# A change to a kernel

A Trainium2 kernel in raw Bass. Each change is traced through the code before it is run; then its result is given, and at the end why.

## The inputs

From the reference program:

~~~python
D_MODEL = 1024
BATCH = 1
SEQ = 256
DEPTH = 1
CHUNK = 64
Q_BLOCK = 128
DSA_HEADS = 8
DSA_HEAD_DIM = D_MODEL // DSA_HEADS
IDX_HEADS = 8
IDX_DIM = 64
IDX_TOPK_MAX = 256
GLA_HEADS = 4
GLA_DK = D_MODEL // 2 // GLA_HEADS
GLA_DV = D_MODEL // GLA_HEADS
GATE_RANK = 16
GATE_TAU = 16.0
N_EXPERTS = 32
TOP_K = 4
D_FF = D_MODEL
SWIGLU_LIMIT = 7.0
SWIGLU_ALPHA = 1.702
EXPERT_BLOCK = 128
EPS = 1e-6
IN_SIZES = (DSA_HEADS * DSA_HEAD_DIM, DSA_HEADS * DSA_HEAD_DIM, DSA_HEADS * DSA_HEAD_DIM,
            IDX_HEADS * IDX_DIM, IDX_DIM, IDX_HEADS,
            GLA_HEADS * GLA_DK, GLA_HEADS * GLA_DK, GLA_HEADS * GLA_DV, GLA_HEADS * GLA_DV,
            GATE_RANK, D_MODEL, D_MODEL)
IN_WIDTH = sum(IN_SIZES)
kernel_name = 'hybrid_dsa_gla_moe_adaln_block'
_drawn_inputs = setup_inputs
def setup_inputs(seed: int = 0) -> dict:
    key = jax.random.key(seed)
    ks = jax.random.split(key, 24)
    D = D_MODEL
    def nrm(k, shape, scale):
        return jax.random.normal(k, shape, jnp.float32) * scale
    return {
        'x': nrm(ks[0], (BATCH, SEQ, D), 1.0),
        'c': nrm(ks[1], (BATCH, D), 1.0),
        'w_ada': nrm(ks[2], (DEPTH, D, 6 * D), D ** -0.5),
        'b_ada': nrm(ks[3], (DEPTH, 6 * D), 0.02),
        'norm1_g': 1.0 + nrm(ks[4], (DEPTH, D), 0.02),
        'w_in': nrm(ks[5], (DEPTH, D, IN_WIDTH), D ** -0.5),
        'w_gate_lr': nrm(ks[6], (DEPTH, GATE_RANK, GLA_HEADS * GLA_DK), GATE_RANK ** -0.5),
        'b_gate': nrm(ks[7], (DEPTH, GLA_HEADS * GLA_DK), 0.1),
        'gla_norm_g': 1.0 + nrm(ks[8], (DEPTH, GLA_DV), 0.02),
        'w_branch_a': nrm(ks[9], (DEPTH, DSA_HEADS * DSA_HEAD_DIM, D), (DSA_HEADS * DSA_HEAD_DIM) ** -0.5),
        'w_branch_b': nrm(ks[10], (DEPTH, GLA_HEADS * GLA_DV, D), (GLA_HEADS * GLA_DV) ** -0.5),
        'w_out': nrm(ks[11], (DEPTH, D, D), D ** -0.5),
        'norm2_g': 1.0 + nrm(ks[12], (DEPTH, D), 0.02),
        'router_w': nrm(ks[13], (DEPTH, D, N_EXPERTS), D ** -0.5),
        'router_b': nrm(ks[14], (DEPTH, N_EXPERTS), 0.01),
        'w_gate_up': nrm(ks[15], (DEPTH, N_EXPERTS, D, 2 * D_FF), D ** -0.5),
        'b_gate_up': nrm(ks[16], (DEPTH, N_EXPERTS, 2 * D_FF), 0.02),
        'w_down': nrm(ks[17], (DEPTH, N_EXPERTS, D_FF, D), D_FF ** -0.5),
        'b_down': nrm(ks[18], (DEPTH, N_EXPERTS, D), 0.02),
        'final_g': 1.0 + nrm(ks[19], (D,), 0.02),
    }
def setup_inputs(seed=0):
    import zlib
    import numpy as np
    out = dict(_drawn_inputs(seed))
    spreads = {}
    factors = {'gla_norm_g': 3.889,
     'b_gate_up': 6.732,
     'b_down': 8.0,
     'final_g': 7.897,
     'router_b': 3.764}
    for name, (base, spread) in spreads.items():
        noise = np.random.default_rng([zlib.crc32(name.encode()), seed]).standard_normal(out[name].shape)
        drawn = base * np.exp(spread * noise) if base else spread * noise
        out[name] = __import__('jax').numpy.asarray(drawn.astype(out[name].dtype))
    for name, factor in factors.items():
        out[name] = (out[name] * factor).astype(out[name].dtype)
    return out
~~~

## The kernel

This version passes the check below. Parts that the changes do not touch are left out, as marked.

~~~python
import itertools
import math
from contextlib import ExitStack
import concourse.bass as bass
from concourse import mybir
F32 = mybir.dt.float32
I32 = mybir.dt.int32
BF16 = mybir.dt.bfloat16
ALU = mybir.AluOpType
ACT = mybir.ActivationFunctionType
AX = mybir.AxisListType
ds = bass.ds
P = 128
CHUNK = 64
EPS = 1e-6
IDX_DIM = 64
GATE_TAU = 16.0
TOP_K = 4
LIMIT = 7.0
ALPHA = 1.702
GATE_MOST = LIMIT / (1.0 + math.exp(-ALPHA * LIMIT))
HIDDEN = -1.0e30
GONE = -3.0e38
PAD = -2.0e38
SLOTS = 64
PLAN = (
# ... lines 27 to 44 left out
NUMBER = {name: n for n, (name, _) in enumerate(PLAN)}
TAKER = dict(PLAN)
FIRST = ["ada0", "ada1", "ada2", "colA", "xT0", "xT2", "ada3", "colB", "xT1", "xT3"]
TAKEN = [(name, TAKER[name]) for name in FIRST] + PLAN[10:]
OUT_COUNT = {name: 1 + sum(1 for _, w in TAKEN[:n] if w == who) for n, (name, who) in enumerate(TAKEN)}
PIECES = (
# ... lines 51 to 58 left out
PIECE_NO = {(kind, c): n for n, (kind, c, _) in enumerate(PIECES)}
def hybrid_block(nc, x, c, w_ada, b_ada, norm1_g, w_in, w_gate_lr, b_gate, gla_norm_g, w_branch_a, w_branch_b, w_out,
                 norm2_g, router_w, router_b, w_gate_up, b_gate_up, w_down, b_down, final_g, out):
    _, T, D = x.shape
    TT, KT = T // P, D // P
    H = D // P
    IH = 8
    GH = 4
    DV = D // GH
    NCH = T // CHUNK
    RANK = w_gate_lr.shape[1]
    E = w_gate_up.shape[1]
    MAXB = E + T * TOP_K // SLOTS
# ... lines 72 to 78 left out
    def columns(w, a, n):
        return w[0, :, a:a + n].rearrange("(k p) n -> p k n", p=P)
    def piece_source(kind, i):
        w = {"ada": w_ada, "wa": w_branch_a, "wb": w_branch_b, "wo": w_out}.get(kind, w_in)
        return columns(w, col.get(kind, 0) + 512 * i, 512)
    with ExitStack() as ctx:
        KB = 1024
        base = 16512
        def sb(name, at_kb, shape, dt=F32):
            return nc.alloc_sbuf_tensor_at(name, shape, dt, offset=base + int(at_kb * KB))
        def sem(name):
            return ctx.enter_context(nc.semaphore(name))
        piece = [sb(f"piece{i}", 16 * i, [P, KT, 512]) for i in range(NP2)]
        gu_slot = [sb(f"gu_slot{j}", 8 * j, [P, 2048]) for j in range(8)]
        dn_slot = [sb(f"dn_slot{j}", 64 + 8 * j, [P, 2, D]) for j in range(4)]
        bd = sb("bd", 96, [E, D])
        bias3 = sb("bias3", 100, [3 * E, 2 * D], BF16)
        vb = sb("vb", 64, [P, TT, D])
        G = sb("G", 72, [P, GH * T])
# ... lines 98 to 101 left out
        S = [None, sb("S1", 72, [P, GH * DV]), sb("S2", 84, [P, GH * DV]), sb("S3", 92, [P, GH * DV])]
# ... lines 103 to 106 left out
        AT = sb("AT", 96, [P, 512])
        qiT = sb("qiT", 98, [P, IH // 2, T])
        kiT = sb("kiT", 102, [P, T])
        xs = sb("xs", 104, [P, TT, D])
# ... lines 111 to 136 left out
        gt2 = sb("gt2", 180, [P, D])
# ... lines 138 to 143 left out
        fgb = sb("fgb", 190, [P, D])
        ident = sb("ident", 194, [P, P])
# ... lines 146 to 148 left out
        before = sb("before", 195.5, [P, P])
# ... lines 150 to 154 left out
        def small(name, shape, dt=F32):
            n = 1
            for s in shape[1:]:
                n *= s
            t = sb(name, m_at[0], shape, dt)
            m_at[0] += (n * 4 + 31) // 32 * 32 / KB
            assert base + m_at[0] * KB <= 229368
            return t
# ... lines 163 to 176 left out
        sq = small("sq", [P, 8])
        sqe = small("sqe", [P, 8])
        root = small("root", [P, 8])
        rs = small("rs", [P, 8])
# ... lines 181 to 214 left out
        param_rows = sb("param_rows", 144, [4 * KT + GH, P])
        rowt = sb("rowt", 176, [P, TT, 512])
        xg = sb("xg", 128, [P, 4, P])
        gx = sb("gx", 130, [P, 512])
        gcl = sb("gcl", 132, [P, 512])
        sig = sb("sig", 134, [P, 512])
        ucl = sb("ucl", 136, [P, 512])
        act_t = sb("act_t", 138, [P, 512])
        actT = sb("actT", 140, [P, 4, P])
        ysb = sb("ysb", 142, [P, 512])
        sel = sb("sel", 144, [P, TT, SLOTS])
        selw = sb("selw", 144.5, [P, TT, 2, SLOTS])
        selwT = sb("selwT", 145.5, [P, T])
        wT = sb("wT", 147, [E, T])
        esel = sb("esel", 148, [3 * E, SLOTS], BF16)
        final = sb("final", 0, [P, TT, D])
        junk2 = sb("junk2", 132, [P, D])
        bank = [ctx.enter_context(nc.psum_tensor(f"bank{i}", [P, 512], F32)) for i in range(8)]
        sum_bank = [[bank[6], bank[7]], [bank[4], bank[5]]]
        tile_full = sem("tile_full")
        out_act = sem("out_act")
        out_dve = sem("out_dve")
        piece_in = [sem(f"piece_in{i}") for i in range(NP2)]
        x_in, wsm_in, wgl_in, late_in = (sem(n) for n in ("x_in", "wsm_in", "wgl_in", "late_in"))
        param_in, param_full, param_out = (sem(n) for n in ("param_in", "param_full", "param_out"))
        g2_in, fg_in, brow_in = sem("g2_in"), sem("fg_in"), sem("brow_in")
        modq_ready = sem("modq_ready")
        pool_step, dve_step, act_step = sem("pool_step"), sem("dve_step"), sem("act_step")
        consts_ready = sem("consts_ready")
        gain1_ready = sem("gain1_ready")
        csig_ready, silc_ready, xss_ready, xvar_ready, xroot_ready, xn_ready = (
            sem(n) for n in ("csig_ready", "silc_ready", "xss_ready", "xvar_ready", "xroot_ready", "xn_ready"))
        softp_ready, gsum_ready, gexp_ready, gdiff_ready, gdec_ready, kd_ready = (
            sem(n) for n in ("softp_ready", "gsum_ready", "gexp_ready", "gdiff_ready", "gdec_ready", "kd_ready"))
        rel_used, at_masked, s_ready = sem("rel_used"), sem("at_masked"), sem("s_ready")
        nmx_ready, exp_ready, prob_ready, gsig_ready = sem("nmx_ready"), sem("exp_ready"), sem("prob_ready"), sem("gsig_ready")
        oss_ready, ovar_ready, oroot_ready, yb_ready = (sem(n) for n in ("oss_ready", "ovar_ready", "oroot_ready", "yb_ready"))
# ... lines 252 to 256 left out
        gu_in = [sem(f"gu_in{j}") for j in range(8)]
        dn_in = [sem(f"dn_in{j}") for j in range(4)]
        bgu_in, bd_in = sem("bgu_in"), sem("bd_in")
        gu_used = [sem(f"gu_used{j}") for j in range(8)]
        dn_used = [sem(f"dn_used{j}") for j in range(3)]
# ... lines 262 to 268 left out
        actT_full, actT_out, y_full, y_out, sc_full, acc_out = (
            sem(n) for n in ("actT_full", "actT_out", "y_full", "y_out", "sc_full", "acc_out"))
        numbers_ready = sem("numbers_ready")
        iota_ready, add_done, last_full = sem("iota_ready"), sem("add_done"), sem("last_full")
        fss_ready, fvar_ready, froot_ready, fin_ready, stored = (
            sem(n) for n in ("fss_ready", "fvar_ready", "froot_ready", "fin_ready", "stored"))
        def tile(name):
            return bank[NUMBER[name] % 8]
        def wait_tile(eng, name):
            eng.wait_ge(tile_full, NUMBER[name] + 1)
        def wait_read(eng, name):
            if name.startswith("sum"):
                eng.wait_ge(modq_ready, int(name[3:]) + 1)
            else:
                wait_tile(eng, name)
        def wait_out(eng, name):
            eng.wait_ge(out_act if TAKER[name] == "A" else out_dve, OUT_COUNT[name])
        class Steps:
            def __init__(self, eng, own):
                self.eng, self.own, self.count, self.last = eng, own, {}, None
            def __call__(self, ins, signal=None):
                signal = signal or self.own
                ins.then_inc(signal, 1)
                self.count[signal.name] = self.count.get(signal.name, 0) + 1
                self.last = (signal, self.count[signal.name])
            def settle(self):
                self.eng.wait_ge(*self.last)
        block = ctx.enter_context(nc.Block())
        @block.sync
        def _(sp):
            def load_expert_piece(e, j):
                if j < 8:
                    sp.dma_start(gu_slot[j][:], w_gate_up[0, e, j * P:(j + 1) * P, :] if isinstance(e, int) else
                                 w_gate_up[0, ds(e, 1), j * P:(j + 1) * P, :].rearrange("a p n -> p (a n)")).then_inc(gu_in[j], 16)
                else:
                    i = j - 8
                    rows = slice(2 * i * P, 2 * (i + 1) * P)
                    sp.dma_start(dn_slot[i][:], w_down[0, e, rows, :].rearrange("(i p) n -> p i n", p=P) if isinstance(e, int) else
                                 w_down[0, ds(e, 1), rows, :].rearrange("a (i p) n -> p (a i) n", p=P)).then_inc(dn_in[i], 16)
            for n, (kind, i, last) in enumerate(PIECES):
                if n >= NP2:
                    wait_read(sp, PIECES[n - NP2][2])
                sp.dma_start(piece[n % NP2][:], piece_source(kind, i)).then_inc(piece_in[n % NP2], 16)
                if n == 3:
                    sp.dma_start(wsm[:, :, 0:96], columns(w_in, col["ki"], 96)).then_inc(wsm_in, 16)
                    sp.dma_start(wsm[:, :, 96:P], columns(w_in, col["lr"], 32)).then_inc(wsm_in, 16)
                if n == 4:
                    sp.dma_start(wgl[:], w_gate_lr[0]).then_inc(wgl_in, 16)
                if n == 7:
                    sp.dma_start(gng[:], gla_norm_g[0:1, :].to_broadcast([P, DV])).then_inc(late_in, 16)
                    sp.dma_start(wr[:], router_w[0].rearrange("(k p) n -> p k n", p=P)).then_inc(late_in, 16)
                    sp.dma_start(rb[:], router_b[0:1, :]).then_inc(late_in, 16)
                if kind in ("wa", "wb"):
                    wait_tile(sp, "o3")
                    load_expert_piece(0, 8 + 2 * (kind == "wb") + i)
            for j in range(8):
                user = [last for n, (_, _, last) in enumerate(PIECES) if n % NP2 == j // 2][-1]
                wait_read(sp, user)
                load_expert_piece(0, j)
            sp.wait_ge(tables_ready, 1)
            with sp.Fori(1, E) as e:
                free = sp.value_load(table_used[0:1, ds(e, 1)], min_val=1, max_val=MAXB + 1)
                for j in range(12):
                    here, used = (gu_in[j], gu_used[j]) if j < 8 else (dn_in[j - 8], (dn_used + [y_full])[j - 8])
                    sp.wait_ge(here, 16 * e)
                    sp.wait_ge(used, free)
                    load_expert_piece(e, j)
            for t in range(TT):
                sp.wait_ge(fin_ready, t + 1)
                sp.dma_start(out[0, t * P:(t + 1) * P, :], final[:, t, :]).then_inc(stored, 16)
            sp.wait_ge(stored, 16 * TT)
        @block.gpsimd
        def _(pool):
            step = Steps(pool, pool_step)
            step(nc.gpsimd.memset(ident[:], 0.0))
            step(nc.gpsimd.memset(ones[:], 1.0))
            step(nc.gpsimd.memset(inv32[:], 1.0 / 32))
            step(nc.gpsimd.memset(stack[:], 0.0))
            step(nc.gpsimd.iota(iota[:], [[1, SLOTS]], base=0, channel_multiplier=0, allow_small_or_imprecise_dtypes=True))
            step.settle()
            step(nc.gpsimd.affine_select(out=ident[:], in_=ident[:], compare_op=ALU.not_equal, fill=1.0, base=0,
                                         pattern=[[-1, P]], channel_multiplier=1))
            for q in range(4):
                v = stack[32 * q:32 * q + 32, :]
                step.settle()
                step(nc.gpsimd.affine_select(out=v, in_=v, compare_op=ALU.not_equal, fill=1.0, base=0,
                                             pattern=[[-1, 32]], channel_multiplier=1))
            step.settle()
            step(nc.gpsimd.affine_select(out=before[:], in_=ones[:], compare_op=ALU.is_gt, fill=0.0, base=0,
                                         pattern=[[1, P]], channel_multiplier=-1))
            step(nc.gpsimd.memset(reset[:], 1.0))
            step.settle()
            step(nc.gpsimd.memset(reset[:].rearrange("p (c i) -> p c i", i=CHUNK)[:, :, 0:1], 0.0), consts_ready)
            wait_out(pool, "AT")
            for half in range(2):
                v = AT[64 * half:64 * half + 64, :].rearrange("p (c i) -> p c i", i=CHUNK)
                step(nc.gpsimd.affine_select(out=v, in_=v, compare_op=ALU.is_ge, fill=0.0, base=0,
                                             pattern=[[0, 2 * GH], [1, CHUNK]], channel_multiplier=-1), at_masked)
            wait_tile(pool, "ya3")
            pool.dma_start(sc2g[:], norm2_g[0:1, :].to_broadcast([P, D])).then_inc(g2_in, 16)
            for part, dst in ((2, gt1), (3, sh2), (5, gt2), (4, fgb)):
                pool.dma_start(dst[:], b_ada[0:1, part * D:(part + 1) * D].to_broadcast([P, D])).then_inc(brow_in, 16)
            wait_tile(pool, "yT3")
            for i in range(3):
                pool.dma_start(bgu[E * i:E * (i + 1), :], b_gate_up[0]).then_inc(bgu_in, 16)
            pool.dma_start(bd[:], b_down[0]).then_inc(bd_in, 16)
            wait_out(pool, "ab5")
            pool.dma_start(fgb[:], final_g.rearrange("(a n) -> a n", a=1).to_broadcast([P, D])).then_inc(fg_in, 16)
            step(nc.gpsimd.iota(steps8[:], [[SLOTS, T // SLOTS]], base=0, channel_multiplier=0,
                                allow_small_or_imprecise_dtypes=True))
            step.settle()
            step(nc.gpsimd.memset(steps8[:, 0:1], -1.0))
            for i in range(3):
                step(nc.gpsimd.iota(expert_no[E * i:E * (i + 1), :], [[0, 1]], base=0, channel_multiplier=1,
                                    allow_small_or_imprecise_dtypes=True))
                step.settle()
            step(nc.gpsimd.iota(number[:], [[0, 1]], base=0, channel_multiplier=1,
                                allow_small_or_imprecise_dtypes=True), numbers_ready)
        @block.scalar
        def _(act):
            step = Steps(act, act_step)
            A = nc.scalar.activation
# ... lines 391 to 393 left out
            act.dma_start(param_rows[4 * KT:4 * KT + GH, :], b_gate[0].rearrange("(h p) -> h p", p=P)).then_inc(param_in, 16)
            act.dma_start(xs[:], x[0].rearrange("(t p) n -> p t n", p=P)).then_inc(x_in, 16)
            def take(name, *ops):
                wait_tile(act, name)
                for n, (o, i, f, kw) in enumerate(ops):
                    ins = A(o, i, f, **kw)
                    if n == len(ops) - 1:
                        step(ins, out_act)
                    else:
                        step(ins)
# ... lines 404 to 434 left out
            def take_qk(dst, kind, i):
                take(f"{kind}{i}", (dst[:, 2 * i:2 * i + 2, :].rearrange("p a b -> p (a b)"), tile(f"{kind}{i}")[:], ACT.Copy, {}))
            def take_rows(dst, kind, i):
                cc, t = divmod(i, TT)
                take(f"{kind}{i}", (dst[:, t, 512 * cc:512 * cc + 512], tile(f"{kind}{i}")[:], ACT.Copy, {}))
# ... lines 440 to 465 left out
            def exps(g):
                n, w = (4, P) if g < 2 else (2, 2 * P)
                act.wait_ge(nmx_ready, g + 1)
                for j in range(n):
                    ins = A(prob[g % 4][:, j * w:(j + 1) * w], prob[g % 4][:, j * w:(j + 1) * w], ACT.Exp,
                            bias=nmx[:, 4 * g + j:4 * g + j + 1], accum_out=esum[:, 4 * g + j:4 * g + j + 1])
                    step(ins, exp_ready if j == n - 1 else None)
            def gate_sig(i):
                cc, t = divmod(i, TT)
                wait_tile(act, f"gb{i}")
                step(A(yb[:, t, 512 * cc:512 * cc + 512], tile(f"gb{i}")[:], ACT.Sigmoid), gsig_ready)
            def take_probT(g):
                if g >= 4:
                    wait_tile(act, f"ya{g - 4}")
                take(f"pt{g}", (probT[g % 4][:], tile(f"pt{g}")[:], ACT.Copy, {}))
            def take_ya(i):
                t, half = divmod(i, 2)
                take(f"ya{i}", (yaT[:, 4 * half:4 * half + 4, t * P:(t + 1) * P],
                                tile(f"ya{i}")[:].rearrange("p (h q) -> p h q", h=4), ACT.Copy, {}))
# ... lines 485 to 510 left out
            def take_sig(dst, kind, i):
                take(f"{kind}{i}", (dst[:, 2 * i:2 * i + 2, :].rearrange("p a b -> p (a b)"), tile(f"{kind}{i}")[:], ACT.Sigmoid, {}))
            def take_T(dst, kind, i):
                t, half = divmod(i, 2)
                take(f"{kind}{i}", (dst[:, 4 * half:4 * half + 4, t * P:(t + 1) * P],
                                    tile(f"{kind}{i}")[:].rearrange("p (h q) -> p h q", h=4), ACT.Copy, {}))
# ... lines 517 to 542 left out
            act.wait_ge(gath_full, 1)
            step(A(gx[:], bank[6][:], ACT.Copy), gx_out)
            act.wait_ge(gxT_full, 1)
            step(A(xg[:].rearrange("p j s -> p (j s)"), bank[7][:], ACT.Copy), xg_out)
            take("wt", (wT[:], tile("wt")[0:E, 0:T], ACT.Copy, {}))
            act.wait_ge(tables_ready, 1)
            nb = act.value_load(table_n[0:1, 0:1], min_val=1, max_val=MAXB)
            with act.Fori(0, nb) as g:
                g1_ = act.snap(g + 1)
                g2_ = act.snap(g + 2)
                act.wait_ge(gu_full, g1_)
                A(sig[:], bank[0][:], ACT.Sigmoid, scale=ALPHA).then_inc(sig_ready, 1)
                act.wait_ge(gath_full, g2_)
                A(gx[:], bank[2][:], ACT.Copy).then_inc(gx_out, 1)
                act.wait_ge(actT_full, g1_)
                A(actT[:].rearrange("p c s -> p (c s)"), bank[4][:], ACT.Copy).then_inc(actT_out, 1)
                act.wait_ge(gxT_full, g2_)
                A(xg[:].rearrange("p j s -> p (j s)"), bank[3][:], ACT.Copy).then_inc(xg_out, 1)
                act.wait_ge(selwT_full, g1_)
                A(selwT[:], bank[1][:, 0:T], ACT.Copy).then_inc(selw_out, 1)
                act.wait_ge(y_full, g2_)
                A(ysb[:], bank[5][:], ACT.Copy).then_inc(y_out, 1)
            step(A(warm[:, 0:1], ident[:, 0:1], ACT.Sqrt))
            for t in range(TT):
                act.wait_ge(add_done, t + 1)
                step(A(junk2[:], xs[:, t, :], ACT.Square, accum_out=sq[:, t:t + 1]), fss_ready)
                step.settle()
            act.wait_ge(fvar_ready, 1)
            step(A(root[:, 0:TT], sqe[:, 0:TT], ACT.Sqrt), froot_ready)
        @block.vector
        def _(dve):
            V = nc.vector
            step = Steps(dve, dve_step)
            def chain(ins, signal=None):
                step(ins, signal)
                step.settle()
            def inverse_root(n, count, seen, var_ready, root_ready, first=0):
                c_ = slice(first, first + n)
                dve.wait_ge(*seen)
                chain(V.tensor_scalar(sqe[:, c_], sq[:, c_], 1.0 / count, EPS, ALU.mult, ALU.add), var_ready)
                dve.wait_ge(root_ready, 1 if n > 1 else first + 1)
                chain(V.reciprocal(rt_a[:, c_], root[:, c_]))
                chain(V.tensor_tensor(rt_b[:, c_], rt_a[:, c_], rt_a[:, c_], ALU.mult))
                chain(V.tensor_tensor(rt_b[:, c_], rt_b[:, c_], sqe[:, c_], ALU.mult))
                chain(V.tensor_scalar(rt_b[:, c_], rt_b[:, c_], -0.5, 1.5, ALU.mult, ALU.add))
                chain(V.tensor_tensor(rs[:, c_], rt_a[:, c_], rt_b[:, c_], ALU.mult))
            dve.wait_ge(csig_ready, 1)
            chain(V.tensor_tensor(csig[:], csig[:], ccol, ALU.mult))
            step(V.tensor_copy(silc[:], csig[:].unsqueeze(2).to_broadcast([P, KT, 32])), silc_ready)
            inverse_root(TT, D, (xss_ready, TT), xvar_ready, xroot_ready)
            for t in range(TT):
                step(V.tensor_scalar(xn[:, t, :], xs[:, t, :], rs[:, t:t + 1], None, ALU.mult), xn_ready)
            chain(V.tensor_scalar(bcol[:, KT:2 * KT], bcol[:, KT:2 * KT], 1.0, None, ALU.add))
            wait_tile(dve, "colA")
# ... lines 597 to 599 left out
            def take_xT(i):
                t, half = divmod(i, 2)
                wait_tile(dve, f"xT{i}")
                for j in range(4):
                    k = 4 * half + j
                    step(V.tensor_scalar(hT[:, k, t * P:(t + 1) * P], tile(f"xT{i}")[:, j * P:(j + 1) * P],
                                         gain1[:, k:k + 1], shift1[:, k:k + 1], ALU.mult, ALU.add), out_dve if j == 3 else None)
# ... lines 607 to 679 left out
            def logits(g):
# ... lines 681 to 687 left out
                L = prob[g % 4][:].rearrange("p (h s) -> p h s", h=n)
# ... lines 689 to 692 left out
            def normalize(g):
                n, w = (4, P) if g < 2 else (2, T)
                dve.wait_ge(exp_ready, g + 1)
                chain(V.reciprocal(erec[:, 4 * g:4 * g + n], esum[:, 4 * g:4 * g + n]))
                for j in range(n):
                    step(V.tensor_scalar(prob[g % 4][:, j * w:(j + 1) * w], prob[g % 4][:, j * w:(j + 1) * w],
                                         erec[:, 4 * g + j:4 * g + j + 1], None, ALU.mult), prob_ready if j == n - 1 else None)
            def gate(i):
                cc, t = divmod(i, TT)
                dst = yb[:, t, 512 * cc:512 * cc + 512]
                dve.wait_ge(gsig_ready, i + 1)
                chain(V.tensor_tensor(dst, tile(f"gb{i}")[:], dst, ALU.mult), out_dve)
                dst = dst.rearrange("p (h v) -> p h v", h=2)
                step(V.tensor_tensor(dst, dst, gng[:].unsqueeze(1).to_broadcast([P, 2, DV]), ALU.mult))
# ... lines 707 to 734 left out
            def take_sum(r):
                cols_ = slice(512 * (r % 2), 512 * (r % 2) + 512)
                dst = (gt1, sh2, sc2g, gt2)[r // 2][:, cols_]
                wait_tile(dve, f"ab{r}")
                if r // 2 == 2:
                    chain(V.tensor_tensor(dst, tile(f"ab{r}")[:], dst, ALU.mult))
                    step(V.tensor_tensor(dst, dst, fgb[:, cols_], ALU.add), out_dve)
                else:
                    step(V.tensor_tensor(dst, tile(f"ab{r}")[:], dst, ALU.add), out_dve)
            def take_wa(i):
                wait_tile(dve, f"wa{i}")
                wait_out(dve, f"ga{i}")
                step(V.tensor_tensor(mergedT[:, 2 * i:2 * i + 2, :].rearrange("p a b -> p (a b)"), tile(f"wa{i}")[:],
                                     gaT[:, 2 * i:2 * i + 2, :].rearrange("p a b -> p (a b)"), ALU.mult), out_dve)
            def take_wb(i):
                m = mergedT[:, 2 * i:2 * i + 2, :].rearrange("p a b -> p (a b)")
                wait_tile(dve, f"wb{i}")
                chain(V.tensor_tensor(tmp[:], tile(f"wb{i}")[:], gmT[:, 2 * i:2 * i + 2, :].rearrange("p a b -> p (a b)"),
                                      ALU.mult), out_dve)
                chain(V.tensor_tensor(m, m, tmp[:], ALU.add), merged_ready)
            def take_wo(i):
                cc, t = divmod(i, TT)
                xv = xs[:, t, 512 * cc:512 * cc + 512]
                wait_tile(dve, f"wo{i}")
                chain(V.tensor_tensor(tmp[:], tile(f"wo{i}")[:], gt1[:, 512 * cc:512 * cc + 512], ALU.mult), out_dve)
                chain(V.tensor_tensor(xv, xv, tmp[:], ALU.add), x2_ready)
                cols_ = slice(512 * cc, 512 * cc + 512)
                step(V.tensor_tensor(h2[:, t, cols_], xv, sc2g[:, cols_], ALU.mult))
            def second_norm(t):
                dve.wait_ge(x2ss_ready, 3 + t)
                chain(V.tensor_tensor(sq[:, t:t + 1], sq[:, t:t + 1], sq[:, TT + t:TT + t + 1], ALU.add))
                inverse_root(1, D, (x2ss_ready, 3 + t), x2var_ready, x2root_ready, first=t)
                for half in range(2):
                    cols_ = slice(512 * half, 512 * half + 512)
                    step(V.scalar_tensor_tensor(h2[:, t, cols_], h2[:, t, cols_], rs[:, t:t + 1], sh2[:, cols_],
                                                ALU.mult, ALU.add), h2_ready)
            def weigh(r):
                n = PIECE_NO["ada", 4 + r]
                w, dst = piece[n % NP2], modq[r % 2]
                dve.wait_ge(piece_in[n % NP2], 16 * (n // NP2 + 1))
                if r >= 2:
                    wait_tile(dve, f"ab{r - 2}")
                chain(V.tensor_scalar(dst[:], w[:, 0, :], csig[:, 0:1], None, ALU.mult))
                for k in range(1, KT):
                    chain(V.scalar_tensor_tensor(dst[:], w[:, k, :], csig[:, k:k + 1], dst[:], ALU.mult, ALU.add),
                          modq_ready if k == KT - 1 else None)
# ... lines 781 to 827 left out
            for t in range(TT):
                dve.wait_ge(rexp_ready, t + 1)
                step.settle()
                chain(V.scalar_tensor_tensor(wts[:, t, :], eexp[:, t, :], 1.0, chosen[:, t, :], ALU.mult, ALU.mult,
                                             accum_out=rt_a[:, t:t + 1]))
                chain(V.reciprocal(rt_b[:, t:t + 1], rt_a[:, t:t + 1]))
                chain(V.tensor_scalar(wts[:, t, :], wts[:, t, :], rt_b[:, t:t + 1], None, ALU.mult), wts_ready)
            wait_tile(dve, "rt")
            for t in range(TT):
                step(V.scalar_tensor_tensor(first_slot[:, t:t + 1], tile("rt")[:, t * E:t * E + 1], 1.0, chosen[:, t, 0:1],
                                            ALU.add, ALU.mult))
            step.settle()
            for t in range(TT):
                ins = V.tensor_scalar(sel[:, t, :], iota[:], 1.0, first_slot[:, t:t + 1], ALU.add, ALU.is_equal)
# ... lines 842 to 848 left out
            chain(V.tensor_scalar(le[:], cum[0:MAXB + 1, :], number[0:MAXB + 1, :], None, ALU.is_le))
            chain(V.tensor_reduce(eofc[:], le[:], AX.X, ALU.add))
            step(V.tensor_copy(eofw[:], eofc[:].to_broadcast([MAXB + 1, 3 * E])), eofc_ready)
            chain(V.tensor_tensor(cumx[:], cum[:], blocks[:], ALU.subtract))
            for t in range(TT):
                chain(V.scalar_tensor_tensor(slot_id[:, t, :], cumx[:], float(SLOTS), tile("rt")[:, t * E:(t + 1) * E],
                                             ALU.mult, ALU.add), out_dve if t == 1 else None)
                chain(V.scalar_tensor_tensor(slot_id[:, t, :], slot_id[:, t, :], 1.0, chosen[:, t, :], ALU.add, ALU.mult))
                chain(V.tensor_scalar(slot_id[:, t, :], slot_id[:, t, :], -1.0, None, ALU.add))
            wait_tile(dve, "te")
            step(V.tensor_scalar(of_block[:], tile("te")[0:3 * E, 0:MAXB + 1], expert_no[:], None, ALU.is_equal))
            chain(V.tensor_scalar(eof[:], tile("te")[0:1, 0:MAXB + 1], float(E - 1), None, ALU.min), out_dve)
            step(V.tensor_copy(table_e[:], eof[:]))
            step(V.tensor_scalar(need_w[:], eof[:], 16.0, 16.0, ALU.mult, ALU.add))
            chain(V.tensor_scalar(usedf[:], cumx[0:1, :], 1.0, None, ALU.add))
            step(V.tensor_copy(table_w[:], need_w[:]))
            step(V.tensor_copy(table_used[:], usedf[:]))
            chain(V.tensor_copy(table_n[:], cum[0:1, E - 1:E]), tables_ready)
            def select(e):
                for t in range(TT):
                    ins = V.tensor_scalar(sel[:, t, :], iota[:], slot_id[:, t, ds(e, 1)], None, ALU.is_equal)
                ins.then_inc(sel_ready, 1)
            def select_weights(e, g):
                V.tensor_scalar(esel[:], ones[0:3 * E, 0:SLOTS], of_block[:, g], None, ALU.mult)
                for t in range(TT):
                    ins = V.tensor_scalar(selw[:, t, :, :], iota[:].unsqueeze(1).to_broadcast([P, 2, SLOTS]),
                                          slot_id[:, t, ds(e, 1)], wts[:, t, ds(e, 1)], ALU.is_equal, ALU.mult)
                ins.then_inc(selw_ready, 1)
            e0 = dve.value_load(table_e[0:1, 0:1], min_val=0, max_val=E - 1)
            select_weights(e0, slice(0, 1))
            for n, s_ in enumerate(gu_used + dn_used + [y_full]):
                step(V.memset(primer[:, n:n + 1], 0.0), s_)
            step(V.memset(primer[:, 13:14], 0.0), acc_out)
            step(V.memset(selwT[:], 0.0), selw_out)
            step(V.memset(ysb[:], 0.0), y_out)
            def add_rows(g1_):
                dve.wait_ge(sc_full, g1_)
                for q in range(2):
                    cols_ = slice(512 * q, 512 * q + 512)
                    dve.wait_ge(row_added if q else acc_out, g1_)
                    for t in range(TT):
                        ins = V.tensor_tensor(rowt[:, t, :], sum_bank[t][q][:], gt2[:, cols_], ALU.mult)
                    ins.then_inc(row_scaled[q], 1)
                    dve.wait_ge(row_scaled[q], g1_)
                    for t in range(TT):
                        ins = V.tensor_tensor(xs[:, t, cols_], xs[:, t, cols_], rowt[:, t, :], ALU.add)
                    ins.then_inc(acc_out if q else row_added, 1)
            nb = dve.value_load(table_n[0:1, 0:1], min_val=1, max_val=MAXB)
            with dve.Fori(0, nb) as g:
                g1_ = dve.snap(g + 1)
                e = dve.value_load(table_e[0:1, ds(g + 1, 1)], min_val=0, max_val=E - 1)
                dve.wait_ge(gath_full, g1_)
                dve.wait_ge(selw_ready, g1_)
# ... lines 902 to 905 left out
                dve.wait_ge(gu_full, g1_)
                V.tensor_scalar(ucl[:], bank[1][:], LIMIT + 1.0, 1.0 - LIMIT, ALU.min, ALU.max).then_inc(ucl_ready, 1)
                dve.wait_ge(sig_ready, g1_)
                V.scalar_tensor_tensor(gcl[:], bank[0][:], LIMIT, sig[:], ALU.min, ALU.mult).then_inc(gs_ready, 1)
                dve.wait_ge(gs_ready, g1_)
                V.scalar_tensor_tensor(act_t[:], gcl[:], GATE_MOST, ucl[:], ALU.min, ALU.mult).then_inc(act_ready, 1)
                dve.wait_ge(selwT_full, g1_)
                select_weights(e, ds(g + 1, 1))
            dve.wait_ge(acc_out, dve.snap(nb + 1))
            for t in range(TT):
                dve.wait_ge(last_full, t + 1)
                for q in range(2):
                    ins = V.tensor_tensor(rowt[:, q, :], sum_bank[t][q][:], gt2[:, 512 * q:512 * q + 512], ALU.mult)
                chain(ins)
                chain(V.tensor_tensor(xs[:, t, :], xs[:, t, :], rowt[:].rearrange("p q n -> p (q n)"), ALU.add), add_done)
            inverse_root(TT, D, (fss_ready, TT), fvar_ready, froot_ready)
            dve.wait_ge(fg_in, 16)
            dve.wait_ge(gu_in[0], 16 * E)
            for t in range(TT):
                step(V.scalar_tensor_tensor(final[:, t, :], xs[:, t, :], rs[:, t:t + 1], fgb[:], ALU.mult, ALU.mult), fin_ready)
        @block.tensor
        def _(pe):
            M = nc.tensor.matmul
            filled = [0]
            def begin(name):
                assert PLAN[filled[0]][0] == name, (PLAN[filled[0]][0], name)
                if filled[0] >= 8:
                    wait_out(pe, PLAN[filled[0] - 8][0])
                filled[0] += 1
                return tile(name)
            def full(ins):
                ins.then_inc(tile_full, 1)
            def arrived(kind, c):
                n = PIECE_NO[kind, c]
                pe.wait_ge(piece_in[n % NP2], 16 * (n // NP2 + 1))
                return piece[n % NP2]
            def modulation_part(name, a):
                w = arrived("ada", a)
                ps = begin(name)
                for r in range(2):
                    for q in range(4):
                        k = 4 * r + q
                        ins = M(ps[32 * q:32 * q + 32, :], silc[:, k, :], w[:, k, :], start=(r == 0), stop=(r == 1),
                                tile_position=(0, 32 * q))
                full(ins)
            def by_feature(kind, c, src):
                w = arrived(kind, c)
                for j in range(2):
                    ps = begin(f"{kind}{2 * c + j}")
                    for f in range(2):
                        for k in range(KT):
                            a = (2 * j + f) * P
                            ins = M(ps[:, f * T:(f + 1) * T], w[:, k, a:a + P], src[:, k, :], start=(k == 0), stop=(k == KT - 1))
                    full(ins)
            def by_token(kind, c, src):
                w = arrived(kind, c)
                for t in range(TT):
                    ps = begin(f"{kind}{2 * c + t}")
                    for k in range(KT):
                        ins = M(ps[:], src[:, k, t * P:(t + 1) * P], w[:, k, :], start=(k == 0), stop=(k == KT - 1))
                    full(ins)
            def transposes(name, src, t, half):
                ps = begin(name)
                for j in range(4):
                    a = (4 * half + j) * P
                    ins = nc.tensor.transpose(ps[:, j * P:(j + 1) * P], src[:, t, a:a + P], ident[:])
                full(ins)
            pe.wait_ge(consts_ready, 1)
            pe.wait_ge(param_in, 64)
            nc.tensor.transpose(bank[7][:, 0:4 * KT + GH], param_rows[:], ident[0:4 * KT + GH, 0:4 * KT + GH]).then_inc(param_full, 1)
            pe.wait_ge(silc_ready, 1)
            def modulation_columns(ps, a, i):
                wait_out(pe, f"ada{i}")
                for f in range(4):
                    ins = M(ps[:, a + f:a + f + 1], modp[i][:, f * P:(f + 1) * P], inv32[:, 0:1], start=True, stop=True)
                return ins
# ... lines 982 to 1057 left out
            def state_half(n, half):
                cn = n - 1
                r, t = 64 * (cn % 2), cn // 2
                ps = tile(f"s{n}{'ab'[half]}")
                for j in range(2):
                    h = 2 * half + j
                    yield M(ps[:, j * DV:(j + 1) * DV], kdt[r:r + 64, t, h * P:(h + 1) * P], vb[r:r + 64, t, h * DV:(h + 1) * DV],
                            start=True, stop=True)
# ... lines 1066 to 1080 left out
            def logit_products(g):
                ps = begin(f"lg{g}")
                if g < 2:
                    t, w, heads = 0, P, range(4 * g, 4 * g + 4)
                else:
                    t, w, heads = 1, T, range(2 * (g - 2), 2 * (g - 2) + 2)
                for j, h in enumerate(heads):
                    ins = M(ps[:, j * w:(j + 1) * w], qaT[:, h, t * P:(t + 1) * P], kaT[:, h, 0:w], start=True, stop=True)
                full(ins)
            def prob_transposes(g):
                ps = begin(f"pt{g}")
                pe.wait_ge(prob_ready, g + 1)
                for j in range(4):
                    ins = nc.tensor.transpose(ps[:, j * P:(j + 1) * P], prob[g % 4][:, j * P:(j + 1) * P], ident[:])
                full(ins)
# ... lines 1096 to 1150 left out
            def add_parts(r):
                ps = begin(f"ab{r}")
                pe.wait_ge(modq_ready, r + 1)
                full(M(ps[:], ones[:], modq[r % 2][:], start=True, stop=True))
# ... lines 1155 to 1190 left out
            def gather(into, also=None):
                for t in range(TT):
                    for q in range(2):
                        ins = M(into[64 * q:64 * q + 64, :], sel[:, t, :], h2[:, t, 512 * q:512 * q + 512],
                                start=(t == 0), stop=(t == TT - 1))
                        if also is not None and t == 0 and q == 0:
                            ins.then_inc(also, 1)
                ins.then_inc(gath_full, 1)
            def gather_transposes(into):
                for j in range(4):
                    ins = nc.tensor.transpose(into[:, j * P:(j + 1) * P], gx[:, j * P:(j + 1) * P], ident[:])
                ins.then_inc(gxT_full, 1)
# ... lines 1203 to 1214 left out
            def scatter():
                for t in range(TT):
                    for q in range(2):
                        ins = M(sum_bank[t][q][:], selwT[64 * q:64 * q + 64, t * P:(t + 1) * P], ysb[64 * q:64 * q + 64, :],
                                start=True, stop=True)
                ins.then_inc(sc_full, 1)
# ... lines 1221 to 1224 left out
            with pe.Fori(0, nb) as g:
# ... lines 1226 to 1231 left out
                for k in range(KT):
                    pe.wait_ge(gu_in[k], landed)
                    for u in range(2):
                        for q in range(2):
                            cols_ = slice(1024 * u + 512 * q, 1024 * u + 512 * q + 512)
                            ins = M(bank[u][64 * q:64 * q + 64, :], xg[:, k % 4, 64 * (k // 4):64 * (k // 4) + 64],
                                    gu_slot[k][:, cols_], start=(k == 0), stop=(k == KT - 1))
                    ins.then_inc(gu_used[k] if k < KT - 1 else gu_full, 1)
                    if k == 0:
                        for u in range(2):
                            for q in range(2):
                                cols_ = slice(1024 * u + 512 * q, 1024 * u + 512 * q + 512)
                                M(bank[u][64 * q:64 * q + 64, :], esel[:], bias3[:, cols_], start=False, stop=False)
                        pe.wait_ge(y_out, g1_)
                        scatter()
                pe.wait_ge(sel_ready, g2_)
                gather(bank[2], gu_used[KT - 1])
                pe.wait_ge(ucl_ready, g1_)
                for t in range(TT):
                    ins = nc.tensor.transpose(bank[1][:, t * P:(t + 1) * P], selw[:, t, :, :].rearrange("p a s -> p (a s)"), ident[:])
                ins.then_inc(selwT_full, 1)
                pe.wait_ge(acc_out, g2_)
                pe.wait_ge(act_ready, g1_)
                for j in range(4):
                    ins = nc.tensor.transpose(bank[4][:, j * P:(j + 1) * P], act_t[:, j * P:(j + 1) * P], ident[:])
                ins.then_inc(actT_full, 1)
                pe.wait_ge(gx_out, g2_)
                gather_transposes(bank[3])
                pe.wait_ge(actT_out, g1_)
                for f in range(KT):
                    if f % 2 == 0:
                        pe.wait_ge(dn_in[f // 2], landed)
                    for q in range(2):
                        ins = M(bank[5][64 * q:64 * q + 64, :], actT[:, f % 4, 64 * (f // 4):64 * (f // 4) + 64],
                                dn_slot[f // 2][:, f % 2, 512 * q:512 * q + 512], start=(f == 0), stop=(f == KT - 1))
                    if f % 2 == 1:
                        ins.then_inc(dn_used[f // 2] if f < KT - 1 else y_full, 1)
            pe.wait_ge(bd_in, 16)
            wait_out(pe, "wt")
            pe.wait_ge(acc_out, pe.snap(nb + 1))
            def bias_rows(t):
                for q in range(2):
                    M(sum_bank[t][q][:], wT[:, t * P:(t + 1) * P], bd[:, 512 * q:512 * q + 512], start=True, stop=False)
            def last_rows(t):
                for q in range(2):
                    ins = M(sum_bank[t][q][:], selwT[64 * q:64 * q + 64, t * P:(t + 1) * P], ysb[64 * q:64 * q + 64, :],
                            start=False, stop=True)
                ins.then_inc(last_full, 1)
            bias_rows(0)
            pe.wait_ge(selw_out, pe.snap(nb + 1))
            pe.wait_ge(y_out, pe.snap(nb + 1))
            last_rows(0)
            bias_rows(1)
            last_rows(1)
_INS = ['x', 'c', 'w_ada', 'b_ada', 'norm1_g', 'w_in', 'w_gate_lr', 'b_gate', 'gla_norm_g', 'w_branch_a', 'w_branch_b',
        'w_out', 'norm2_g', 'router_w', 'router_b', 'w_gate_up', 'b_gate_up', 'w_down', 'b_down', 'final_g']
def kernel(**inputs):
    import numpy as np
    import concourse.bacc as bacc
    from concourse.bass_utils import run_bass_kernel_spmd
    nc = bacc.Bacc("TRN2", target_bir_lowering=False, num_devices=1)
    arrays, args = {}, []
    for name in _INS:
        a = np.ascontiguousarray(inputs[name])
        arrays[f"in_{name}"] = a
        args.append(nc.dram_tensor(f"in_{name}", a.shape, mybir.dt.from_np(a.dtype), kind="ExternalInput").ap())
    out = nc.dram_tensor("out_0", inputs['x'].shape, F32, kind="ExternalOutput").ap()
# ... lines 1299 to 1302 left out
~~~

## The check

Each version is built for the chip and then run in the instruction-level simulator with its race detector on. The run must end, and the outputs must be finite and agree with the reference within bounds. A version can fail by a data race, a semaphore race, a deadlock, NaN or inf, wrong values, a read of memory that it has not written, or a refusal by the build. The simulator fills memory that was never written with NaN and refuses most reads of bytes that still belong to an earlier tile.

## Change 1, to the kernel above

~~~diff
--- before.py
+++ after.py
@@ -239,6 +239,7 @@
         param_in, param_full, param_out = (sem(n) for n in ("param_in", "param_full", "param_out"))
         g2_in, fg_in, brow_in = sem("g2_in"), sem("fg_in"), sem("brow_in")
         modq_ready = sem("modq_ready")
+        bd_scaled, ylast_out = sem("bd_scaled"), sem("ylast_out")
         pool_step, dve_step, act_step = sem("pool_step"), sem("dve_step"), sem("act_step")
         consts_ready = sem("consts_ready")
         gain1_ready = sem("gain1_ready")
@@ -303,8 +304,9 @@
                 else:
                     i = j - 8
                     rows = slice(2 * i * P, 2 * (i + 1) * P)
-                    sp.dma_start(dn_slot[i][:], w_down[0, e, rows, :].rearrange("(i p) n -> p i n", p=P) if isinstance(e, int) else
-                                 w_down[0, ds(e, 1), rows, :].rearrange("a (i p) n -> p (a i) n", p=P)).then_inc(dn_in[i], 16)
+                    sp.dma_start(dn_slot[i][:].rearrange("p r n -> p (r n)"),
+                                 w_down[0, e, rows, :].rearrange("(p r) n -> p (r n)", r=2) if isinstance(e, int) else
+                                 w_down[0, ds(e, 1), rows, :].rearrange("a (p r) n -> p (a r n)", r=2)).then_inc(dn_in[i], 16)
             for n, (kind, i, last) in enumerate(PIECES):
                 if n >= NP2:
                     wait_read(sp, PIECES[n - NP2][2])
@@ -334,9 +336,11 @@
                     sp.wait_ge(used, free)
                     load_expert_piece(e, j)
             for t in range(TT):
-                sp.wait_ge(fin_ready, t + 1)
-                sp.dma_start(out[0, t * P:(t + 1) * P, :], final[:, t, :]).then_inc(stored, 16)
-            sp.wait_ge(stored, 16 * TT)
+                for q in range(2):
+                    cols_ = slice(512 * q, 512 * q + 512)
+                    sp.wait_ge(fin_ready, 2 * t + q + 1)
+                    sp.dma_start(out[0, t * P:(t + 1) * P, cols_], final[:, t, cols_]).then_inc(stored, 16)
+            sp.wait_ge(stored, 32 * TT)
         @block.gpsimd
         def _(pool):
             step = Steps(pool, pool_step)
@@ -564,11 +568,14 @@
                 A(ysb[:], bank[5][:], ACT.Copy).then_inc(y_out, 1)
             step(A(warm[:, 0:1], ident[:, 0:1], ACT.Sqrt))
             for t in range(TT):
-                act.wait_ge(add_done, t + 1)
-                step(A(junk2[:], xs[:, t, :], ACT.Square, accum_out=sq[:, t:t + 1]), fss_ready)
-                step.settle()
-            act.wait_ge(fvar_ready, 1)
-            step(A(root[:, 0:TT], sqe[:, 0:TT], ACT.Sqrt), froot_ready)
+                for q in range(2):
+                    act.wait_ge(add_done, 2 * t + q + 1)
+                    step.settle()
+                    step(A(junk2[:, 0:512], xs[:, t, 512 * q:512 * q + 512], ACT.Square, accum_out=sq[:, 2 * q + t:2 * q + t + 1]),
+                         fss_ready)
+            for t in range(TT):
+                act.wait_ge(fvar_ready, t + 1)
+                step(A(root[:, t:t + 1], sqe[:, t:t + 1], ACT.Sqrt), froot_ready)
         @block.vector
         def _(dve):
             V = nc.vector
@@ -855,6 +862,8 @@
                                              ALU.mult, ALU.add), out_dve if t == 1 else None)
                 chain(V.scalar_tensor_tensor(slot_id[:, t, :], slot_id[:, t, :], 1.0, chosen[:, t, :], ALU.add, ALU.mult))
                 chain(V.tensor_scalar(slot_id[:, t, :], slot_id[:, t, :], -1.0, None, ALU.add))
+            dve.wait_ge(bd_in, 16)
+            step(V.tensor_tensor(bd[:], bd[:], gt2[0:E, :], ALU.mult), bd_scaled)
             wait_tile(dve, "te")
             step(V.tensor_scalar(of_block[:], tile("te")[0:3 * E, 0:MAXB + 1], expert_no[:], None, ALU.is_equal))
             chain(V.tensor_scalar(eof[:], tile("te")[0:1, 0:MAXB + 1], float(E - 1), None, ALU.min), out_dve)
@@ -912,17 +921,27 @@
                 dve.wait_ge(selwT_full, g1_)
                 select_weights(e, ds(g + 1, 1))
             dve.wait_ge(acc_out, dve.snap(nb + 1))
+            dve.wait_ge(y_full, nb + 1)
+            dve.wait_ge(y_out, nb + 1)
+            for q in range(2):
+                r = slice(64 * q, 64 * q + 64)
+                V.tensor_tensor(ysb[r, :], bank[5][r, :], gt2[r, 512 * q:512 * q + 512], ALU.mult).then_inc(ylast_out, 1)
             for t in range(TT):
                 dve.wait_ge(last_full, t + 1)
                 for q in range(2):
-                    ins = V.tensor_tensor(rowt[:, q, :], sum_bank[t][q][:], gt2[:, 512 * q:512 * q + 512], ALU.mult)
-                chain(ins)
-                chain(V.tensor_tensor(xs[:, t, :], xs[:, t, :], rowt[:].rearrange("p q n -> p (q n)"), ALU.add), add_done)
-            inverse_root(TT, D, (fss_ready, TT), fvar_ready, froot_ready)
+                    cols_ = slice(512 * q, 512 * q + 512)
+                    step(V.tensor_tensor(xs[:, t, cols_], sum_bank[t][q][:], xs[:, t, cols_], ALU.add), add_done)
             dve.wait_ge(fg_in, 16)
+            step.settle()
             dve.wait_ge(gu_in[0], 16 * E)
             for t in range(TT):
-                step(V.scalar_tensor_tensor(final[:, t, :], xs[:, t, :], rs[:, t:t + 1], fgb[:], ALU.mult, ALU.mult), fin_ready)
+                step(V.tensor_tensor(final[:, t, :], xs[:, t, :], fgb[:], ALU.mult))
+                dve.wait_ge(fss_ready, 2 * t + 2)
+                chain(V.tensor_tensor(sq[:, t:t + 1], sq[:, t:t + 1], sq[:, TT + t:TT + t + 1], ALU.add))
+                inverse_root(1, D, (fss_ready, 2 * t + 2), fvar_ready, froot_ready, first=t)
+                for q in range(2):
+                    cols_ = slice(512 * q, 512 * q + 512)
+                    step(V.tensor_scalar(final[:, t, cols_], final[:, t, cols_], rs[:, t:t + 1], None, ALU.mult), fin_ready)
         @block.tensor
         def _(pe):
             M = nc.tensor.matmul
@@ -1253,7 +1272,7 @@
                 pe.wait_ge(acc_out, g2_)
                 pe.wait_ge(act_ready, g1_)
                 for j in range(4):
-                    ins = nc.tensor.transpose(bank[4][:, j * P:(j + 1) * P], act_t[:, j * P:(j + 1) * P], ident[:])
+                    ins = nc.tensor.transpose(bank[4][:, j * P:(j + 1) * P], act_t[:].rearrange("p (i m r) -> p i r m", i=2, r=2)[:, j // 2, j % 2, :], ident[:])
                 ins.then_inc(actT_full, 1)
                 pe.wait_ge(gx_out, g2_)
                 gather_transposes(bank[3])
@@ -1277,11 +1296,12 @@
                     ins = M(sum_bank[t][q][:], selwT[64 * q:64 * q + 64, t * P:(t + 1) * P], ysb[64 * q:64 * q + 64, :],
                             start=False, stop=True)
                 ins.then_inc(last_full, 1)
+            pe.wait_ge(bd_scaled, 1)
             bias_rows(0)
+            bias_rows(1)
             pe.wait_ge(selw_out, pe.snap(nb + 1))
-            pe.wait_ge(y_out, pe.snap(nb + 1))
+            pe.wait_ge(ylast_out, 2)
             last_rows(0)
-            bias_rows(1)
             last_rows(1)
 _INS = ['x', 'c', 'w_ada', 'b_ada', 'norm1_g', 'w_in', 'w_gate_lr', 'b_gate', 'gla_norm_g', 'w_branch_a', 'w_branch_b',
         'w_out', 'norm2_g', 'router_w', 'router_b', 'w_gate_up', 'b_gate_up', 'w_down', 'b_down', 'final_g']
~~~

### Trace

1. The diff, hunk by hunk.
- Two semaphores are added, `bd_scaled` and `ylast_out`.
- SP: the `dn_slot[i]` load now places rows 2p and 2p+1 of a 256-row group on partition p.
- SP: the output store is split in halves; `fin_ready` targets are 1..4 and `stored` is 64.
- ACT tail: squares are taken in halves into `sq` columns 2q+t, and there is one Sqrt per t.
- DVE: `bd` is scaled in place by `gt2[0:E, :]`, signalling `bd_scaled`.
- DVE tail: `ysb` is rewritten as `bank[5]` times `gt2`, signalling `ylast_out`; the residual add comes straight from PSUM; the final norm runs per t.
- PE loop: the transposes of `act_t` read with stride 2.
- PE tail: it waits for `bd_scaled`, runs `bias_rows(1)` directly after `bias_rows(0)`, and replaces the `y_out` wait by `ylast_out` 2.

2. Does the new weight row order match the new transposes? The view `"(p r) n -> p (r n)"` with r=2 takes [256, 1024] to [128, 2048], and the destination view is also [128, 2048]. In slot i, `dn_slot[i][p, r, :]` is row 256i+2p+r. `act_t` holds hidden half q on partitions 64q..64q+63. The view `"p (i m r) -> p i r m"` gives m=128, and index j picks feature 256(j//2)+2m+(j%2).
- f=0: `actT[:, 0, 0:64]` holds features 2m; `dn_slot[0][:, 0]` holds rows 2p. They match.
- f=5: q=1, j=1, features 512+2m+1; `dn_slot[2][:, 1]` holds rows 512+2p+1. They match.
- f=7: features 512+256+2m+1; `dn_slot[3][:, 1]` holds rows 768+2p+1. They match.
The stride lies along the free dimension, so partitions still come from dim 0. The dynamic form carries an extra axis a of size 1, so its shape is also [128, 2048].

3. Is the scaled `bd` ready and correct? Pool increments `bd_in` once by 16, and DVE waits for 16 before reading. Both inputs are SBUF tensors starting at partition 0. `gt2` is a row broadcast to all partitions plus a product with `ones`, so `gt2[0:E]` holds the right row. PE waits `bd_scaled` 1 before `bias_rows(0)`. The bias contribution carries its gain once, and the tail no longer multiplies by `gt2`, so the algebra agrees provided that `ysb` is scaled as well.

4. Are the tail counts right? `add_done` goes 1..4 in order (t, q), and ACT waits 2t+q+1 in the same order. `sq` columns are 0, 2, 1, 3, and DVE adds columns t and TT+t = t+2 after `fss_ready` 2t+2. `inverse_root(1, ..., first=t)` increments `fvar_ready` to t+1 and waits `froot_ready` t+1; ACT waits `fvar_ready` t+1. ACT reaches its Sqrt loop only after all four squares, which need only `add_done`, so there is no cycle. `fin_ready` reaches 2t+q+1, matching the stores, and four stores give 64.

5. Is `final` safe to write? It covers 0..8 KiB, which is `gu_slot[0]`. DVE waits `gu_in[0]` 16*E for the last load, and the `last_full` waits place PE's loop reads earlier. The full-width multiply into `final` precedes the settled chain of `inverse_root`, so the in-place scaling follows it with a wait. This closes.

6. Do the waits before the new `ysb` write hold? `y_full` gets 1 from the primer and 1 per trip; after nb trips it is nb+1. `y_out` gets 1 from the memset and 1 per ACT trip, also nb+1. So DVE writes `ysb` after ACT's last copy and after PE's last product into `bank[5]`. The earlier reader of `ysb`, `scatter()` in the last trip, comes before that trip's down products on PE, and `y_full` at nb+1 follows them. Partitions 0..63 take columns 0..511 of `gt2` and partitions 64..127 take 512..1023, as the layout requires. One operand is PSUM and one SBUF, with matching quadrants. The write is legal and ordered against ACT.

7. Who else touches `bank[5]` meanwhile? `sum_bank = [[bank[6], bank[7]], [bank[4], bank[5]]]`, so `bias_rows(1)` writes `bank[4]` for q=0 and `bank[5]` for q=1, with `start=True`. The new PE order is:
`pe.wait_ge(bd_scaled, 1)`, `bias_rows(0)`, `bias_rows(1)`, the `selw_out` wait, `pe.wait_ge(ylast_out, 2)`.
Thus the bias product into `bank[5]` is issued before the wait on `ylast_out`, and the `y_out` wait is gone.

8. Can an earlier PE wait still protect `bank[5]`? Each candidate is tested with nb=1 (g=0), then with general nb.
- `bd_in` and `bd_scaled`: set before the expert loop, so they say nothing about the last copy.
- `wait_out(pe, "wt")`: ACT takes "wt" before its loop, so it is satisfied earlier.
- `acc_out` nb+1: the loop already waits `pe.wait_ge(acc_out, g2_)`, with g2_ = 2 at g=0, and nb+1 in the last trip, before the down products. After the loop this wait is already met.
- In the last trip `y_out` is waited at g1_ = nb, which covers the previous block's copy only.
- `actT_out` at nb precedes the down products; it protects `bank[4]`, whose last reader is the `actT` copy, and not `bank[5]`.
So nothing holds PE after `y_full` reaches nb+1.

9. What runs beside that product? `y_full` at nb+1 releases ACT's `A(ysb[:], bank[5][:], ACT.Copy)`. DVE's two reads `bank[5][r, :]` come only after that copy, by `y_out` nb+1. PE needs only two products into banks 6 and 7 and one into 4 before it writes all 128 partitions and 512 columns of `bank[5]`. Neither ACT's read nor DVE's reads are ordered before this write. In the unchanged kernel `pe.wait_ge(y_out, nb+1)` stood ahead of `bias_rows(1)`, and that order closed the pair. The Trainium skill's PSUM page says that two engines on one bank and quadrant at once are not arbitrated and collide. The DVE reads might also find the bias product in place of the expert output, which would make `ysb` wrong.

10. Could this turn into a hang instead? `ylast_out` still reaches 2, because DVE needs only `acc_out`, `y_full` and `y_out`, all produced without PE's tail. PE then goes on to `last_rows`. No wait is starved.

11. Weighing. The row reorder, the gain folded into `bd`, the half-width tail and all counts close. The fault is `bias_rows(1)` moved above the only wait that protects `bank[5]`: PE's write is unordered with ACT's copy and with DVE's scaled reads, on every schedule. Wrong values would follow from it, but the unordered PSUM access is met first. The forecast is a data race on `bank[5]`.

Verdict before the run: it fails with a data race (chance of passing: 4 in 100).

### Result

The version failed with a data race.

~~~text
PsumBankConflict: PSUM bank conflict (core 0): Activation READ(bank5) and the earlier PE WRITE(bank5) both use PSUM bank 5, partitions 0-31, and nothing orders them: the earlier instruction is PE instruction #3429 and engine Activation is only synchronized with PE instructions through #3425.
Prior Instruction I-2878 :  PE Matmult out=[dt.float32@bank5_set:[[512, 128], [1, 512]]] in=[dt.float32@bd_65_set+512:[[1024, 32], [1, 512]], dt.float32@wT_206_set+128:[[256, 32], [1, 128]]] start_tensor_calc=True stop_tensor_calc=False tile_size=(32, 128) tile_position=(0, 0) 
Current Instruction I-760 : ACT Activation wait:S[y_full]>=R[Activation_tmp_749] out=[dt.float32@ysb_202_set:[[512, 128], [1, 512]]] in=[dt.float32@bank5_set:[[512, 128], [1, 512]], 0, 1, 0] func=ActivationFunctionType.Copy  update:S[y_out]++1
~~~

## Trying a fix

Steps 7 to 9 found this. The message's PE Matmult reads `bd` at offset 512 and `wT` at 128, so it is `bias_rows(1)` with q=1; the reader is ACT's last `ysb` copy. PE must pass `ylast_out` 2 first, which also covers DVE's reads of `bank[5]`.

~~~diff
--- before.py
+++ after.py
@@ -1299,8 +1299,8 @@
             pe.wait_ge(bd_scaled, 1)
             bias_rows(0)
-            bias_rows(1)
             pe.wait_ge(selw_out, pe.snap(nb + 1))
             pe.wait_ge(ylast_out, 2)
             last_rows(0)
+            bias_rows(1)
             last_rows(1)
 _INS = ['x', 'c', 'w_ada', 'b_ada', 'norm1_g', 'w_in', 'w_gate_lr', 'b_gate', 'gla_norm_g', 'w_branch_a', 'w_branch_b',
~~~

ACT's copy raises `y_out`, DVE waits for nb+1 before its two reads, and `ylast_out` 2 then releases PE, so the write to `bank[5]` follows all three reads. DVE needs only banks 6 and 7 after `last_full` 1, so no cycle arises and no count changes. What remains is a fault the first one hid, in the new tail or the row order, both of which recount cleanly. A pass is likely. Chance of passing: 90 in 100.

The patched version passed the check.

The run confirms that the patched order clears the race and that the rest of the change passes the check; the patched version was not run on a chip. The patch cures the fault. It gives up the early issue of `bias_rows(1)`, the q=0 product into `bank[4]` included, whose last reader `actT_out` already covers. That product could stay early, or the whole call could stand right after the `ylast_out` wait; no run tested either.

## Why change 1 failed

The rule is that two engines' accesses to one PSUM bank and quadrant must be ordered, and a write that replaces data must come after every read that still needs that data. The first half comes from the PSUM page that step 9 cites. Before the change, `pe.wait_ge(y_out, pe.snap(nb + 1))` stood ahead of `bias_rows(1)` and protected `bank[5]`.

A chip could be harmed too (not run), if the accesses meet or the write comes first: the PSUM skill page says a TensorE write and a ScalarE read on one bank and quadrant at once raise `PSUM_COLLISION` and the reader mostly gets wrong data. By the code, a later read also finds the bias product in place of the expert output.

The trace in hindsight. The forecast was right. Steps 7 to 9 decided it, and they hold: the map from `sum_bank` to `bank[5]`, the search of the candidate PE waits, and the ACT copy released by `y_full`. The second pair, the write against DVE's reads of `bank[5]`, is unreported; the patched version keeps those reads and orders the write after them. It also keeps the row reorder, the scaled `bd` and the half-width tail, so the check accepts what steps 2 to 5 closed.

To carry over. When a PSUM write is moved ahead of a wait, list every access by another engine to the same bank and quadrants that the wait ordered before it, and check that the remaining waits on the writer cover each of them. For an access inside a loop, the last trip's must be covered and not only the previous trip's.
